# Splitting the last tile's final normalisation and its store across GpSimd, ScalarE and VectorE, and reordering the closing norm steps

A Trainium2 kernel in raw Bass, reviewed for correctness before it was run.

## The reference

~~~python
import jax, jax.numpy as jnp
from jax import lax
import numpy as np
D_MODEL = 1024
BATCH = 1
SEQ = 1024
DEPTH = 1
DEC_BATCH = 8
DEC_SEQ = 4
PAST_LEN = 2048
PAGE_SIZE = 128
N_META = 16
RET_HEADS = 4
RET_DK = 128
RET_DV = 128
RET_CHUNK = 128
MLA_HEADS = 4
Q_LORA = 384
KV_LORA = 256
QK_NOPE = 128
QK_ROPE = 64
V_DIM = 128
D_FF = 2816
CONV_W = 3
ATTN_BLOCK = 128
ROPE_THETA = 10000.0
EPS = 1e-6
RET_W = RET_HEADS * RET_DV
MLA_W = MLA_HEADS * V_DIM
MIX_W = RET_W + MLA_W
SOFTMAX_SCALE = (QK_NOPE + QK_ROPE) ** -0.5
IN_WIDTHS = (RET_HEADS * RET_DK, RET_HEADS * RET_DK, RET_W, RET_W, Q_LORA, KV_LORA, QK_ROPE)
IN_W = sum(IN_WIDTHS)
IN_SPLITS = tuple(int(s) for s in np.cumsum(IN_WIDTHS)[:-1])
kernel_name = 'hybrid_retention_mla_convffn_step'
def rmsnorm(x, g):
    xf = x.astype(jnp.float32)
    y = xf * lax.rsqrt(jnp.mean(xf * xf, axis=-1, keepdims=True) + EPS)
    return (y * g.astype(jnp.float32)).astype(x.dtype)
def rope(x, pos):
    d = x.shape[-1]
    inv = ROPE_THETA ** (-jnp.arange(0, d, 2, dtype=jnp.float32) / d)
    ang = pos.astype(jnp.float32)[:, None] * inv[None, :]
    cos = jnp.cos(ang)[:, None, :]
    sin = jnp.sin(ang)[:, None, :]
    xf = x.astype(jnp.float32)
    x1, x2 = xf[..., : d // 2], xf[..., d // 2:]
    return jnp.concatenate([x1 * cos - x2 * sin, x1 * sin + x2 * cos], axis=-1).astype(x.dtype)
def retention_log_decay():
    return jnp.log1p(-jnp.exp2(-5.0 - jnp.arange(RET_HEADS, dtype=jnp.float32)))
def mixer_inputs(h, pos, w_in, g_q, w_uq, g_kv, w_uk):
    B, T, _ = h.shape
    z = h @ w_in
    q_r, k_r, v_r, g_r, c_q, c_kv, k_pe = jnp.split(z, IN_SPLITS, axis=-1)
    q_r = rope(q_r.reshape(B, T, RET_HEADS, RET_DK), pos)
    k_r = rope(k_r.reshape(B, T, RET_HEADS, RET_DK), pos) * (RET_DK ** -0.5)
    v_r = v_r.reshape(B, T, RET_HEADS, RET_DV)
    q = (rmsnorm(c_q, g_q) @ w_uq).reshape(B, T, MLA_HEADS, QK_NOPE + QK_ROPE)
    q_pe = rope(q[..., QK_NOPE:], pos)
    q_lat = jnp.einsum('bthn,chn->bthc', q[..., :QK_NOPE], w_uk)
    c_kv = rmsnorm(c_kv, g_kv)
    k_pe = rope(k_pe[:, :, None, :], pos)[:, :, 0, :]
    return q_r, k_r, v_r, g_r, q_lat, q_pe, c_kv, k_pe
def retention_chunk(state, q, k, v, log_gamma):
    L = q.shape[1]
    n = jnp.arange(L, dtype=jnp.float32)
    diff = n[:, None] - n[None, :]
    decay = jnp.where(diff >= 0, jnp.exp(log_gamma[:, None, None] * jnp.maximum(diff, 0.0)), 0.0)
    qf, kf, vf = q.astype(jnp.float32), k.astype(jnp.float32), v.astype(jnp.float32)
    scores = jnp.einsum('blhd,bmhd->bhlm', qf, kf) * decay[None]
    inner = jnp.einsum('bhlm,bmhe->blhe', scores, vf)
    q_dec = qf * jnp.exp((n + 1.0)[:, None] * log_gamma[None, :])[None, :, :, None]
    cross = jnp.einsum('blhd,bhde->blhe', q_dec, state)
    k_dec = kf * jnp.exp((L - 1.0 - n)[:, None] * log_gamma[None, :])[None, :, :, None]
    new_state = jnp.exp(L * log_gamma)[None, :, None, None] * state + jnp.einsum('blhd,blhe->bhde', k_dec, vf)
    return new_state, inner + cross
def retention_prompt(q, k, v, log_gamma):
    B, T = q.shape[0], q.shape[1]
    state0 = jnp.zeros((B, RET_HEADS, RET_DK, RET_DV), jnp.float32)
    state, o_meta = retention_chunk(state0, q[:, :N_META], k[:, :N_META], v[:, :N_META], log_gamma)
    nc = (T - N_META) // RET_CHUNK
    def to_chunks(a):
        return a[:, N_META:].reshape(B, nc, RET_CHUNK, a.shape[2], a.shape[3]).swapaxes(0, 1)
    def step(s, xs):
        return retention_chunk(s, xs[0], xs[1], xs[2], log_gamma)
    state, o = lax.scan(step, state, (to_chunks(q), to_chunks(k), to_chunks(v)))
    o = o.swapaxes(0, 1).reshape(B, nc * RET_CHUNK, RET_HEADS, RET_DV)
    return jnp.concatenate([o_meta, o], axis=1), state
def mla_attend(q_lat, q_pe, segments):
    qf = q_lat.astype(jnp.float32)
    pf = q_pe.astype(jnp.float32)
    scores = []
    for c_kv, k_pe, mask in segments:
        s = (jnp.einsum('bqhc,bkc->bhqk', qf, c_kv.astype(jnp.float32))
             + jnp.einsum('bqhr,bkr->bhqk', pf, k_pe.astype(jnp.float32))) * SOFTMAX_SCALE
        scores.append(jnp.where(mask, s, -jnp.inf))
    p = jax.nn.softmax(jnp.concatenate(scores, axis=-1), axis=-1)
    out = 0.0
    start = 0
    for c_kv, _, _ in segments:
        n = c_kv.shape[1]
        out = out + jnp.einsum('bhqk,bkc->bqhc', p[..., start:start + n], c_kv.astype(jnp.float32))
        start += n
    return out
def mla_prompt(q_lat, q_pe, c_kv, k_pe):
    B, T = q_lat.shape[0], q_lat.shape[1]
    mpos = jnp.arange(N_META)
    out_meta = mla_attend(q_lat[:, :N_META], q_pe[:, :N_META],
                          ((c_kv[:, :N_META], k_pe[:, :N_META], mpos[None, :] <= mpos[:, None]),))
    nb = (T - N_META) // ATTN_BLOCK
    kpos = jnp.arange(T)
    qb = q_lat[:, N_META:].reshape(B, nb, ATTN_BLOCK, MLA_HEADS, KV_LORA).swapaxes(0, 1)
    pb = q_pe[:, N_META:].reshape(B, nb, ATTN_BLOCK, MLA_HEADS, QK_ROPE).swapaxes(0, 1)
    starts = N_META + jnp.arange(nb) * ATTN_BLOCK
    def block(args):
        ql, qp, s0 = args
        qpos = s0 + jnp.arange(ATTN_BLOCK)
        return mla_attend(ql, qp, ((c_kv, k_pe, kpos[None, :] <= qpos[:, None]),))
    out = lax.map(block, (qb, pb, starts))
    out = out.swapaxes(0, 1).reshape(B, nb * ATTN_BLOCK, MLA_HEADS, KV_LORA)
    return jnp.concatenate([out_meta, out], axis=1)
def mixer_output(o_r, g_r, o_lat, w_uv, w_out):
    B, T = g_r.shape[0], g_r.shape[1]
    of = o_r.astype(jnp.float32)
    of = of * lax.rsqrt(jnp.mean(of * of, axis=-1, keepdims=True) + EPS)
    ret = of.reshape(B, T, RET_W) * jax.nn.silu(g_r.astype(jnp.float32))
    mla = jnp.einsum('bthc,chv->bthv', o_lat, w_uv.astype(jnp.float32)).reshape(B, T, MLA_W)
    return jnp.concatenate([ret, mla], axis=-1).astype(w_out.dtype) @ w_out
def conv_ffn(h, buf, w_up, conv_w, conv_b, w_down):
    u = h @ w_up
    T = u.shape[1]
    up = jnp.concatenate([buf.astype(u.dtype), u], axis=1)
    c = conv_b
    for j in range(CONV_W):
        c = c + conv_w[j] * up[:, j:j + T]
    a, g = jnp.split(c, 2, axis=-1)
    y = (jax.nn.silu(g) * a) @ w_down
    return y, up[:, up.shape[1] - (CONV_W - 1):]
def setup_inputs(seed: int = 0) -> dict:
    key = jax.random.key(seed)
    ks = jax.random.split(key, 24)
    n_pages = PAST_LEN // PAGE_SIZE
    n_used = DEC_BATCH * n_pages
    n_pool = n_used + n_used // 4
    def nrm(k, shape, scale=1.0):
        return jax.random.normal(k, shape, jnp.float32) * scale
    page_table = jax.random.permutation(ks[6], n_pool)[:n_used].reshape(DEC_BATCH, n_pages).astype(jnp.int32)
    return {
        'x_prompt': nrm(ks[0], (BATCH, SEQ, D_MODEL)),
        'x_sample': nrm(ks[1], (DEC_BATCH, DEC_SEQ, D_MODEL)),
        'cache_kv_latent': nrm(ks[2], (DEPTH, n_pool, PAGE_SIZE, KV_LORA)),
        'cache_k_rope': nrm(ks[3], (DEPTH, n_pool, PAGE_SIZE, QK_ROPE)),
        'state_retention': nrm(ks[4], (DEPTH, DEC_BATCH, RET_HEADS, RET_DK, RET_DV), 0.3),
        'state_ffn_conv': nrm(ks[5], (DEPTH, DEC_BATCH, CONV_W - 1, 2 * D_FF)),
        'page_table': page_table,
        'meta_tokens': nrm(ks[7], (N_META, D_MODEL)),
        'g_mix': 1.0 + nrm(ks[8], (DEPTH, D_MODEL), 0.01),
        'w_in': nrm(ks[9], (DEPTH, D_MODEL, IN_W), D_MODEL ** -0.5),
        'g_q': 1.0 + nrm(ks[10], (DEPTH, Q_LORA), 0.01),
        'w_uq': nrm(ks[11], (DEPTH, Q_LORA, MLA_HEADS * (QK_NOPE + QK_ROPE)), Q_LORA ** -0.5),
        'g_kv': 1.0 + nrm(ks[12], (DEPTH, KV_LORA), 0.01),
        'w_uk': nrm(ks[13], (DEPTH, KV_LORA, MLA_HEADS, QK_NOPE), KV_LORA ** -0.5),
        'w_uv': nrm(ks[14], (DEPTH, KV_LORA, MLA_HEADS, V_DIM), KV_LORA ** -0.5),
        'w_out': nrm(ks[15], (DEPTH, MIX_W, D_MODEL), MIX_W ** -0.5),
        'g_ffn': 1.0 + nrm(ks[16], (DEPTH, D_MODEL), 0.01),
        'w_up': nrm(ks[17], (DEPTH, D_MODEL, 2 * D_FF), D_MODEL ** -0.5),
        'conv_w': nrm(ks[18], (DEPTH, CONV_W, 2 * D_FF), CONV_W ** -0.5),
        'conv_b': nrm(ks[19], (DEPTH, 2 * D_FF), 0.01),
        'w_down': nrm(ks[20], (DEPTH, D_FF, D_MODEL), D_FF ** -0.5),
        'g_final': 1.0 + nrm(ks[21], (D_MODEL,), 0.01),
    }
def reference(x_prompt, x_sample, cache_kv_latent, cache_k_rope, state_retention, state_ffn_conv,
              page_table, meta_tokens, g_mix, w_in, g_q, w_uq, g_kv, w_uk, w_uv, w_out,
              g_ffn, w_up, conv_w, conv_b, w_down, g_final):
    B = x_prompt.shape[0]
    hp = jnp.concatenate([jnp.broadcast_to(meta_tokens.astype(x_prompt.dtype)[None], (B, N_META, D_MODEL)),
                          x_prompt], axis=1)
    Tp = hp.shape[1]
    pos_p = jnp.arange(Tp)
    hs = x_sample
    DB, Ls = hs.shape[0], hs.shape[1]
    past_len = page_table.shape[1] * PAGE_SIZE
    pos_s = past_len + jnp.arange(Ls)
    log_gamma = retention_log_decay()
    past_mask = jnp.ones((Ls, past_len), dtype=bool)
    self_mask = jnp.tril(jnp.ones((Ls, Ls), dtype=bool))
    kv_p, pe_p, ret_p, conv_p = [], [], [], []
    kv_s, pe_s, ret_s, conv_s = [], [], [], []
    for l in range(DEPTH):
        a = rmsnorm(hp, g_mix[l])
        q_r, k_r, v_r, g_r, q_lat, q_pe, c_kv, k_pe = mixer_inputs(a, pos_p, w_in[l], g_q[l], w_uq[l], g_kv[l], w_uk[l])
        o_r, st = retention_prompt(q_r, k_r, v_r, log_gamma)
        o_lat = mla_prompt(q_lat, q_pe, c_kv, k_pe)
        hp = hp + mixer_output(o_r, g_r, o_lat, w_uv[l], w_out[l])
        f, buf = conv_ffn(rmsnorm(hp, g_ffn[l]), jnp.zeros((B, CONV_W - 1, 2 * D_FF), hp.dtype),
                          w_up[l], conv_w[l], conv_b[l], w_down[l])
        hp = hp + f
        kv_p.append(c_kv)
        pe_p.append(k_pe)
        ret_p.append(st.astype(state_retention.dtype))
        conv_p.append(buf.astype(state_ffn_conv.dtype))
        a = rmsnorm(hs, g_mix[l])
        q_r, k_r, v_r, g_r, q_lat, q_pe, c_kv, k_pe = mixer_inputs(a, pos_s, w_in[l], g_q[l], w_uq[l], g_kv[l], w_uk[l])
        st, o_r = retention_chunk(state_retention[l].astype(jnp.float32), q_r, k_r, v_r, log_gamma)
        past_kv = cache_kv_latent[l][page_table].reshape(DB, past_len, KV_LORA)
        past_pe = cache_k_rope[l][page_table].reshape(DB, past_len, QK_ROPE)
        o_lat = mla_attend(q_lat, q_pe, ((past_kv, past_pe, past_mask), (c_kv, k_pe, self_mask)))
        hs = hs + mixer_output(o_r, g_r, o_lat, w_uv[l], w_out[l])
        f, buf = conv_ffn(rmsnorm(hs, g_ffn[l]), state_ffn_conv[l], w_up[l], conv_w[l], conv_b[l], w_down[l])
        hs = hs + f
        kv_s.append(c_kv)
        pe_s.append(k_pe)
        ret_s.append(st.astype(state_retention.dtype))
        conv_s.append(buf.astype(state_ffn_conv.dtype))
    y_prompt = rmsnorm(hp[:, N_META:], g_final)
    y_sample = rmsnorm(hs, g_final)
    return (y_prompt, y_sample,
            jnp.stack(kv_p), jnp.stack(pe_p), jnp.stack(ret_p), jnp.stack(conv_p),
            jnp.stack(kv_s), jnp.stack(pe_s), jnp.stack(ret_s), jnp.stack(conv_s))
_drawn_inputs = setup_inputs
def setup_inputs(seed=0):
    import zlib
    import numpy as np
    out = dict(_drawn_inputs(seed))
    spreads = {}
    factors = {'cache_k_rope': 4.216,
     'g_mix': 3.979,
     'g_q': 8.0,
     'g_kv': 5.921,
     'g_ffn': 5.739,
     'conv_b': 8.0,
     'g_final': 5.492}
    for name, (base, spread) in spreads.items():
        noise = np.random.default_rng([zlib.crc32(name.encode()), seed]).standard_normal(out[name].shape)
        drawn = base * np.exp(spread * noise) if base else spread * noise
        out[name] = __import__('jax').numpy.asarray(drawn.astype(out[name].dtype))
    for name, factor in factors.items():
        out[name] = (out[name] * factor).astype(out[name].dtype)
    return out
~~~

## The kernel before

This version passed the check below.

Parts that the change does not touch are left out, as marked.

~~~python
import math
from collections import namedtuple
from contextlib import ExitStack, contextmanager
import numpy as np
import concourse.bass as bass
from concourse import mybir
F32 = mybir.dt.float32
F32R = mybir.dt.float32r
I32 = mybir.dt.int32
ALU = mybir.AluOpType
ACT = mybir.ActivationFunctionType
AX_X = mybir.AxisListType.X
P = 128
D = 1024
KD = D // P
DEC_B, DEC_T, META, SEQ = 8, 4, 16, 1024
NS = DEC_B * DEC_T
T0 = NS + META
TOK = T0 + SEQ
PROMPT0 = NS
TP = META + SEQ
NT = 1 + SEQ // P
H, DK = 4, 128
QL, KVL, RO = 384, 256, 64
QK = DK + RO
F = 2816
NF = F // P
PAST, PAGE = 2048, 128
NPAGE = PAST // PAGE
EPS = 1e-6
SCALE = float(QK) ** -0.5
GAMMA = [1.0 - 2.0 ** (-5 - h) for h in range(H)]
SCRATCH = {}
MASKED = -1.0e30
COLS = [(0, 358), (358, 358), (716, 356)]
LEAD = 2
FCOLS = [(0, 354), (354, 352), (706, 352)]
# ... lines 38 to 43 left out
class Kit:
# ... lines 45 to 48 left out
    def sb(self, ctx, name, shape, dt=F32):
        return ctx.enter_context(self.nc.sbuf_tensor("s_" + name, list(shape), dt))
    def sb_right(self, ctx, name, shape, dt=F32):
        return ctx.enter_context(self.nc.sbuf_tensor("s_" + name, list(shape), dt, side="right"))
    def ps(self, ctx, name, banks):
        return ctx.enter_context(self.nc.psum_tensor("p_" + name, [P, banks, 512], F32))
    def sem(self, name):
        if self.phase_sems is None:
            return self.whole.enter_context(self.nc.semaphore(name))
        handle = self.nc.alloc_semaphore(name=name)
# ... lines 59 to 61 left out
    def phase(self):
# ... lines 63 to 77 left out
        for h in sems:
            self.nc.release_semaphore(h)
# ... lines 80 to 94 left out
class NormTurn:
# ... lines 96 to 125 left out
    def norm(self, dve, j):
# ... lines 127 to 129 left out
        dve.reciprocal(self.rs[0:n, j:j + 1], self.sd[0:n, j:j + 1]).then_inc(self.inverted, 1)
        dve.wait_ge(self.inverted, j + 1)
        if j >= 2:
            dve.wait_ge(self.turned, 2 * (j - 1))
        dve.scalar_tensor_tensor(out=self.xn[0:n, j % 2, :], in0=self.source(j), scalar=self.rs[0:n, j:j + 1],
                                 in1=self.g_all[0:n, :], op0=ALU.mult, op1=ALU.mult).then_inc(self.normed, 1)
    def turn(self, pe, j):
        n = rows(j)
        pe.wait_ge(self.normed, j + 1)
        for b in range(2):
            if j >= 2:
# ... lines 141 to 161 left out
GROUPS = [("kv", 2432, 320), ("cq", 2048, 384), ("q", 0, 512), ("k", 512, 512), ("v", 1024, 512), ("g", 1536, 512)]
# ... lines 163 to 170 left out
HIGH = 64
FULL = 2
# ... lines 173 to 209 left out
def input_projection(kit, x, t, load_x, ident, xh, xl, gkv_row, gq_row, spill, outs, early, stored):
    nc = kit.nc
    with ExitStack() as c:
# ... lines 213 to 260 left out
        NG = len(GROUPS)
# ... lines 262 to 286 left out
        with nc.Block() as block:
            @block.sync
            def _(sp):
# ... lines 290 to 307 left out
                for i in range(total):
                    g, j = divmod(i, NT)
                    if i + 3 < NT:
                        sp.wait_ge(norm.normed, i + 1)
                        load_x(sp, xt, i + 3, x_loaded[i % 3])
                    if j == 0 and g + 1 < NG:
# ... lines 314 to 321 left out
                    if i == (NG - 1) * NT:
                        lo_done(sp, NG - 1, KD - 1)
                        sp.wait_ge(z_ready, NT * (NG - 1) + 1)
                        sp.wait_ge(norm.normed, NT)
                        for s in range(3):
                            sp.wait_ge(stored[s], 16 * issued[2 * NT - 3 + s])
                        early.load_tables(sp)
                        for tile in range(3):
# ... lines 330 to 333 left out
                    if j == 0 and g >= FULL:
                        for h in range(2):
                            sp.dma_start(spill[name][0:T0, 256 * h:256 * h + 256],
                                         st[HIGH * h:HIGH * h + T0, i % 3, 0:256]).then_inc(stored[i % 3], 16)
                    else:
                        sp.dma_start(spill[name][c0:c0 + n, :], st[0:n, i % 3, 0:w]).then_inc(stored[i % 3], 16)
                    if name == "kv":
                        store_rows(sp, j, outs["kv_s"], outs["kv_p"], st[:, i % 3, 0:KVL], stored[i % 3])
                        store_rows(sp, j, outs["pe_s"], outs["pe_p"], st[:, i % 3, KVL:KVL + RO], stored[i % 3])
            @block.gpsimd
            def _(pool):
# ... lines 345 to 354 left out
                for i in range(total):
                    g, j = divmod(i, NT)
                    if rotary(g):
# ... lines 358 to 362 left out
                        pool.wait_ge(pooled, r + 1)
                        pool.wait_ge(stored[i % 3], 16 * issued[i - 3])
                        dec = tabs["decay"][0:n, 0 if GROUPS[g][0] == "q" else 1, min(j, 1), 0:heads]
                        pool.tensor_tensor(st[0:n, i % 3, 0:w].rearrange("p (h d) -> p h d", h=heads),
# ... lines 367 to 372 left out
            def _(act):
                def hi_part(g, k):
# ... lines 375 to 377 left out
                    elif k == 0:
                        act.wait_ge(w_loaded, 16 * g)
                        if g >= 2:
                            act.wait_ge(z_ready, NT * (g - 1))
                    act.activation(w_hi[:, g % 2, k, 0:w], w_raw[:, k, 0:w], ACT.Copy).then_inc(hi_split, 1)
                def sums(j):
                    act.wait_ge(x_loaded[j % 3], 16 * (j // 3 + 1) + (16 if j % 3 == 0 else 0))
# ... lines 385 to 397 left out
                for i in range(total):
# ... lines 399 to 403 left out
                    if name in ("kv", "cq"):
# ... lines 405 to 411 left out
                        act.activation(sd[0:n, i:i + 1], ss[0:n, i:i + 1], ACT.Sqrt, bias=eps[0:n, :],
                                       scale=1.0 / width).then_inc(rooted, 1)
                    elif not rotary(g):
                        act.wait_ge(z_ready, i + 1)
                        act.wait_ge(stored[i % 3], 16 * issued[i - 3])
                        n, w = reach(g, j)
                        act.activation(st[0:n, i % 3, 0:w], banks[0:n, i % 4, 0:w],
                                       ACT.Copy if name == "v" else ACT.Silu).then_inc(staged_act, 1)
                    if part_of(g, j) is not None:
                        hi_part(g + 1, part_of(g, j))
# ... lines 422 to 424 left out
            def _(dve):
# ... lines 426 to 445 left out
                for i in range(total):
# ... lines 447 to 451 left out
                    if name in ("kv", "cq"):
                        width, gain = (KVL, gkv) if name == "kv" else (QL, gq)
                        dve.wait_ge(rooted, i + 1)
                        dve.reciprocal(rs[0:n, i:i + 1], sd[0:n, i:i + 1]).then_inc(inverted, 1)
                        if i >= 3:
                            dve.wait_ge(stored[i % 3], 16 * issued[i - 3])
                        dve.wait_ge(inverted, i + 1)
                        m = dve.scalar_tensor_tensor(out=st[0:n, i % 3, 0:width], in0=z[:, 0:width],
                                                     scalar=rs[0:n, i:i + 1], in1=gain[0:n, :],
# ... lines 461 to 523 left out
def latent_retention(kit, t, spill, x, ident, w_uv, w_uk, kn, vt, qn, qp, kp, early, ip_stored, ip_issued,
                     state_in, state_out_p, state_out_s, mh, ml, mh_rest):
    nc = kit.nc
    NZ, NC = 3, 3
    with ExitStack() as c:
# ... lines 529 to 553 left out
        S = {n: kit.sem("lp_" + n) for n in (
            "w_uk", "turned", "turn_a", "turn_b", "proj", "proj_out", "pe_ready", "rotated", "added",
            "rturned", "r_out", "v_zero", "k_hi", "q_hi", "q_lo")}
        R = {n: kit.sem("rt_" + n) for n in (
# ... lines 558 to 563 left out
        OWN = 2 * H
# ... lines 565 to 580 left out
        with nc.Block() as block:
# ... lines 582 to 646 left out
            def _(act):
                def turn_out(j):
                    n, c0 = rows(j), col0(j)
                    act.wait_ge(S["turned"], 2 * j + 1)
                    act.activation(zf[:, 0:4, c0:c0 + n], turn_b[:, 0, :].rearrange("p (k d) -> p k d", k=4)[:, :, 0:n],
                                   ACT.Copy).then_inc(S["turn_a"], 1)
                    act.wait_ge(S["turned"], 2 * j + 2)
                    act.activation(kp[:, 0, c0:c0 + n], turn_b[:, 1, P:P + n], ACT.Copy).then_inc(S["k_hi"], 1)
                def items_out(j, place):
                    for n in items_of(j, place):
# ... lines 657 to 662 left out
                        to = (kn if kind == "k" else qn)[:, h, cols[0]:cols[0] + cols[1]]
                        act.activation(to, item_bank(n)[:, 0:cols[1]], ACT.Copy).then_inc(S["proj_out"], 1)
                def q_part(j):
                    act.wait_ge(R["turned"], 2 * j + 1)
# ... lines 667 to 671 left out
                def norm_part(j):
# ... lines 673 to 681 left out
                    act.activation(sd[0:n, j, :], ss[0:n, j, :], ACT.Sqrt, bias=eps[0:n, :], scale=1.0 / DK
                                   ).then_inc(R["rooted"], 1)
                def hi_part(j):
                    n, c0 = rows(j), col0(j)
# ... lines 686 to 709 left out
            def _(dve):
# ... lines 711 to 751 left out
                def keep_part(j):
# ... lines 753 to 756 left out
                    dve.tensor_tensor(pt[0:n, j % 2, :, 0:n], heads(score_b[0:n, :])[:, :, 0:n],
                                      keep[0:n, min(j, 1), :, 0:n], ALU.mult).then_inc(R["kept"], 1)
                def state_part(j):
                    dve.wait_ge(R["state_done"], j + 1)
# ... lines 761 to 770 left out
                def own_part(i):
# ... lines 772 to 774 left out
                    dve.scalar_tensor_tensor(out=part, in0=part, scalar=GAMMA[h] ** DEC_T,
                                             in1=own_bank(i).rearrange("p (b d) -> p b d", b=4),
                                             op0=ALU.mult, op1=ALU.add).then_inc(R["own_set"], 1)
                def gate_part(j):
                    n = rows(j)
                    dve.wait_ge(R["rooted"], j + 1)
                    dve.reciprocal(rs[0:n, j, :], sd[0:n, j, :]).then_inc(R["inverted"], 1)
                    if j >= 2:
                        dve.wait_ge(R["back"], j - 1)
                    dve.wait_ge(R["inverted"], j + 1)
                    dve.tensor_tensor(og[0:n, j % 2], heads(out_b[0:n, 0, :]),
                                      rs[0:n, j, :].unsqueeze(2).to_broadcast([n, H, DK]), ALU.mult
# ... lines 787 to 971 left out
GB = 4
QR = 32
NPG = 8
BP = 4
NBLOCK = DEC_B * NPAGE // (GB * BP)
PAGES = NBLOCK * BP
GBLOCKS = NPAGE // BP
PAGE_KV = GB * KVL
PAGE_W = GB * (KVL + RO)
KEYS_W = (KVL // P) * GB * PAGE + GB // 2 * PAGE
# ... lines 982 to 1015 left out
def attention(kit, t, x, spill, ident, w_uk, w_uv, qn_s, qp_s, kn, vt, qn, qp, kp, mh, ml, room, pages):
# ... lines 1017 to 1019 left out
    NI = len(items)
    with ExitStack() as c:
# ... lines 1022 to 1055 left out
        S = {n: kit.sem("pa_" + n) for n in (
            "causal", "zero", "meta", "meta_out", "scored", "masked", "max_a", "max_b", "max_c", "exped", "sum_a",
            "sum_b", "scaled", "out_done", "hi_out", "lo_out")}
        R = {n: kit.sem("da_" + n) for n in (
# ... lines 1060 to 1081 left out
        for k in range(NI):
# ... lines 1083 to 1086 left out
            B = block_at(k, 1)
# ... lines 1088 to 1168 left out
        with nc.Block() as block:
# ... lines 1170 to 1284 left out
            def _(dve):
                def copy(dst, src):
                    return dve.tensor_copy(dst, src)
                def max_part(i):
# ... lines 1289 to 1300 left out
                    if len(parts) == 2:
                        most = mx[0:nq, i, 2:3]
                        dve.tensor_tensor(most, mx[0:nq, i, 0:1], mx[0:nq, i, 1:2], ALU.max).then_inc(S["max_b"], 1)
                        dve.wait_ge(S["max_b"], last_tiles(i))
                    dve.tensor_scalar(mx[0:nq, i, 3:4], most, -SCALE, None, ALU.mult).then_inc(S["max_c"], 1)
                def scale_part(i):
                    j, nq = items[i][0], geometry(i)[1]
# ... lines 1308 to 1315 left out
                    p = pr[0:nq, i % 2, NS:T0 + P * j]
                    dve.tensor_scalar(p, p, sm[0:nq, i, 3:4], None, ALU.mult).then_inc(S["scaled"], 1)
                def lo_part(i):
                    h, (q0, nq, _) = items[i][1], geometry(i)
# ... lines 1320 to 1322 left out
                def block_max(B):
# ... lines 1324 to 1341 left out
                    dve.wait_ge(R["max_d"], B + 1)
                    dve.tensor_scalar(dmx[:, B, 4:5], dmx[:, B, 3:4], -SCALE, None, ALU.mult).then_inc(R["max_e"], 1)
                def block_sum(B):
                    g, r = divmod(B, GBLOCKS)
# ... lines 1346 to 1355 left out
                    dve.scalar_tensor_tensor(out=dsm[:, B, 4:5], in0=dsm[:, B - 1, 4:5], scalar=dsm[:, B, 2:3],
                                             in1=part, op0=ALU.mult, op1=ALU.add).then_inc(R["sum_b"], 1)
                    if last_of_group(B):
                        dve.wait_ge(R["sum_b"], B + 1)
                        dve.reciprocal(dsm[:, B, 5:6], dsm[:, B, 4:5]).then_inc(R["sum_c"], 1)
                def take_part(B):
# ... lines 1362 to 1368 left out
                    dve.scalar_tensor_tensor(out=total[:], in0=total[:], scalar=dsm[:, B, 2:3], in1=misc,
                                             op0=ALU.mult, op1=ALU.add).then_inc(R["taken"], 1)
                    if last_of_group(B):
                        dve.wait_ge(R["taken"], B + 1)
                        dve.wait_ge(R["sum_c"], g + 1)
                        if g:
                            dve.wait_ge(filled, place["close", g - 1] + 1)
                        dve.tensor_scalar(ol[:], total[:], dsm[:, B, 5:6], None, ALU.mult).then_inc(R["normed"], 1)
                def heads_lo(g):
                    dve.wait_ge(R["hi_out"], g + 1)
# ... lines 1379 to 1400 left out
                for k in range(NI):
# ... lines 1402 to 1407 left out
                    B = block_at(k, 1)
# ... lines 1409 to 1429 left out
            def _(pe):
# ... lines 1431 to 1435 left out
                def meta_part():
                    q = slice(col0(NT - 1), col0(NT - 1) + P)
                    for h in range(H):
                        out = block_b[:, 0, h * META:(h + 1) * META]
                        if h:
                            pe.wait_ge(S["meta"], h)
                        score(out, h, q, slice(NS, T0)).then_inc(S["meta"], 1)
                def score_part(i):
                    h, (q0, nq, _) = items[i][1], geometry(i)
# ... lines 1445 to 1474 left out
                def fill(n):
# ... lines 1476 to 1514 left out
                    elif kind == "close":
                        pe.wait_ge(R["normed"], fills[n][1] + 1)
                        for cc in range(2):
                            m = pe.transpose(out[:, cc * P:(cc + 1) * P], ol[:, cc * P:(cc + 1) * P], ident[:])
# ... lines 1519 to 1600 left out
                for k in range(NI):
# ... lines 1602 to 1612 left out
                    B = block_at(k, 1)
# ... lines 1614 to 1636 left out
UW = DEC_B * (DEC_T + 2)
UALL = UW + LEAD + SEQ
UC = UALL - 2
HALF = 532
PIECE = HALF // 2
HF = NF // 2
FIRST_REST = PIECE - NS
SECOND = UW + FIRST_REST + PIECE
UWIDE = SECOND + HALF
# ... lines 1646 to 1687 left out
def output_projection(kit, c, x, xs, xp, mh, ml, room, ident, par, h_rows, all_banks):
# ... lines 1689 to 1706 left out
    NB = 25
# ... lines 1708 to 1712 left out
    FIRST_TILES, USED = 5, NS + LEAD + SEQ
# ... lines 1714 to 1768 left out
    def scalar(act):
# ... lines 1770 to 1774 left out
        for g in range(2):
            for k in range(KD):
                act.wait_ge(w_in[2 * k // KD], 16 * (g + 1))
                act.activation(w_split[g][:, 0, k, :], w_cols[:, k, :], ACT.Copy).then_inc(hi_split, 1)
        all_split(act, 1)
        for j in range(NT - 1):
# ... lines 1781 to 1878 left out
def conv_ffn(kit, x, y, xs, xp, ident, xh, xl, xh_at, xl_at, par, h_rows, a_rows, ys, yp, room):
    nc = kit.nc
    NO = 2 + 2 * DEC_B
    PAIRS = NF // 2
    NR, NL = 4, 4
    SIDE = 4 * KD * TOK
    with ExitStack() as c:
# ... lines 1886 to 1916 left out
        kb = over_t.take("fd_kb", [P, HF, 512])
        rows_b = over_t.take("fd_rows_b", [NO, 2048])
        state_rows = [rows_a, rows_b, rows_c]
        banks = kit.ps(c, "ff", 8)
        op, token_sums, op_sync, op_scalar, op_gpsimd, op_vector, op_tensor = output_projection(
            kit, c, x, xs, xp, xh, xl, room, ident, par, h_rows, banks)
        norm = op.norm
        STRIPS, STATE_BANKS, SUM_BANKS = 6, (4, 5, 7), (7, 6)
        NBATCH = 2 * NF // 4
        S = {n: kit.sem("ff_" + n) for n in (
            "wd", "pad", "eps_set", "pick", "hi", "lo", "sums", "zero",
            "t_four", "t_hi", "t_lo",
            "c_a1", "c_a2", "c_g1", "c_g2", "m1", "m5", "m6", "m3", "m7", "m2", "m4",
            "ua1", "ua2", "ug1", "ug2", "ua1b", "ua2b", "ug2b",
            "par_a", "par_g", "kept_a", "kept_g", "tap2_a", "tap2_g", "tap1_a", "tap1_g", "conv_a", "conv_g",
            "silu", "act", "a_stored", "few_set", "few_done",
            "h_in", "g_in", "hi_a", "hi_w", "lo_a", "lo_w", "joined", "stepped", "tiled", "added",
            "st_turned", "st_out", "quads_set", "few_summed", "few_added",
            "sq_a", "sq_b", "based", "rooted", "inverted", "normed", "stored")}
        kab_in = [kit.sem(f"fd_kab{i}") for i in range(HF)]
        lane_in = [[kit.sem(f"fd_lane{i}_{s}") for s in range(NL)] for i in range(3)]
        S["wa"], S["wg"] = room.wa, room.wg
        K = ("a", "g")
        PRODUCTS = ("m1", "m5", "m6", "m3", "m7", "m2", "m4")
        w_up, w_down = x["w_up"][0], x["w_down"][0]
        def wait_past(eng, sem, count):
            if not isinstance(count, int) or count > 0:
                eng.wait_ge(sem, count)
        def splits(n):
            return 4 * n if isinstance(n, int) and n <= 2 else n * 7 - 6
        def plain(n):
            return isinstance(n, int) and n < 2
        def bank_pair(b):
            return banks[:, b:b + 2, 0:PIECE]
        def x_pair(m):
            return bank_pair(2 * m)
        def plain_banks(n):
            return {"a1": 2 * n, "a2": 4, "g1": 2 * (1 - n), "g2": 6}
        Y_PAIR = bank_pair(4)
# ... lines 1956 to 1974 left out
        STEPS = [(p, t) for p in range(7) for t in range(HF)]
# ... lines 1976 to 2006 left out
        def piece(p, m):
            row, half = {0: (0, 0), 1: (4, 1), 2: (0, 1), 3: (0, 1), 4: (4, 1), 5: (0, 0), 6: (4, 0)}[p]
            return row + m, half
        def y_part(tile, half):
            return y_acc[:, tile, half * 512:(half + 1) * 512]
        with nc.Block() as block:
            @block.sync
            def _(sp):
# ... lines 2015 to 2087 left out
                sp.wait_ge(S["m4"], NF - 2)
                for i in range(HF, HF + NL):
                    load_lanes(i)
                sp.dma_start(hs[:], h_rows[0:NS, :]).then_inc(S["h_in"], 16)
                for tile in range(KD):
                    sp.dma_start(y_acc[:, tile, :], h_rows[T0 + P * tile:T0 + P * (tile + 1), :]).then_inc(S["h_in"], 16)
                sp.dma_start(g_final[:], x["g_final"].partition_broadcast(P)).then_inc(S["g_in"], 16)
                sp.wait_ge(S["st_out"], NBATCH)
                for n, buf in enumerate(state_rows):
                    c0, c1 = n * 2048, min((n + 1) * 2048, 2 * F)
                    sp.dma_start(y["ffn_conv_prompt"][0, 0][:, c0:c1], buf[0:2, 0:c1 - c0]).then_inc(S["stored"], 16)
                    sp.dma_start(y["ffn_conv_sample"][0].rearrange("b r f -> (b r) f")[:, c0:c1],
                                 buf[2:NO, 0:c1 - c0]).then_inc(S["stored"], 16)
                for i in range(HF + NL, len(STEPS)):
                    load_lanes(i)
                    if i == 2 * HF + NL:
                        sp.wait_ge(S["normed"], 1)
                        sp.dma_start(ys, hs[:]).then_inc(S["stored"], 16)
                for tile in range(KD):
                    sp.wait_ge(S["normed"], tile + 2)
                    sp.dma_start(yp[P * tile:P * (tile + 1), :], y_acc[:, tile, :]).then_inc(S["stored"], 16)
                sp.wait_ge(S["stored"], 16 * (2 * len(state_rows) + 1 + KD))
            @block.gpsimd
            def _(pool):
                def sums(n):
                    done = splits(n)
                    base = (n - 2) * 4
                    pool.wait_ge(S["wa"], n * 16 + 16)
                    pool.wait_ge(S["wg"], n * 16 + 16)
                    wait_past(pool, S["lo"], splits(n))
                    pool.tensor_tensor(chain, A21, A22, ALU.add).then_inc(S["sums"], 1)
                    pool.wait_ge(S["lo"], done + 2)
                    pool.tensor_tensor(chain, chain, A11, ALU.subtract).then_inc(S["sums"], 1)
                    pool.wait_ge(S["sums"], base + 2)
                    pool.wait_ge(S["lo"], done + 3)
                    pool.tensor_tensor(chain, A12, chain, ALU.subtract).then_inc(S["sums"], 1)
                    pool.tensor_tensor(A21, A11, A21, ALU.subtract).then_inc(S["sums"], 1)
                def params(n, m, i):
                    kd, ch = K[i], n + NF * i
                    wait_past(pool, S["conv_" + kd], n)
# ... lines 2128 to 2166 left out
                params(0, 0, 1)
                keep(0, 0)
                params(1, 1, 0)
                keep(0, 1)
                params(1, 1, 1)
                sums(2)
                keep(1, 0)
                keep(1, 1)
                params(2, 0, 0)
                params(2, 0, 1)
                step(2, 0)
                step(3, 1)
                with pool.Fori(2, PAIRS - 1) as it:
                    step(it * 2, 0)
                    step(it * 2 + 1, 1)
                step(NF - 2, 0)
                keep(NF - 1, 0)
                keep(NF - 1, 1)
            @block.scalar
            def _(act):
                def hi_part(n, p):
                    if plain(n):
                        act.wait_ge(S["wa" if p < 2 else "wg"], n * 16 + 16)
                        if n == 1 and p == 3:
                            act.wait_ge(S["c_g2"], 1)
                    else:
                        if p in (0, 5, 6):
                            act.wait_ge(S["wa" if p != 6 else "wg"], n * 16 + 16)
                        elif p < 4:
                            act.wait_ge(S["sums"], (n - 2) * 4 + p)
                        else:
                            act.wait_ge(S["sums"], (n - 2) * 4 + 4)
                        if isinstance(n, int) and n == 2:
                            if p in (0, 1):
                                act.wait_ge(S["c_a2"], 1)
                            elif p == 2:
                                act.wait_ge(S["c_g2"], 1)
# ... lines 2204 to 2207 left out
                        else:
                            act.wait_ge(S[PRODUCTS[p]], n - 2)
                    act.activation(rhi[:, slot(n, p), :], split_source(n, p), ACT.Copy).then_inc(S["hi"], 1)
                def first_out(n, m, i):
                    kd = K[i]
# ... lines 2213 to 2223 left out
                def second_out(n, m, i):
# ... lines 2225 to 2232 left out
                    wait_past(act, S["kept_" + kd], n)
                    act.activation(second(i), pair, ACT.Copy).then_inc(S["ua2" if i == 0 else "ug2"], 1)
                def tap2(n, m, i):
                    kd, tap = K[i], now[:, m, i, :]
# ... lines 2237 to 2262 left out
                def t_hi(b):
# ... lines 2264 to 2269 left out
                    act.wait_ge(op.t_pad, 2)
                    act.activation(th[:, b], t_raw[:, b], ACT.Copy).then_inc(S["t_hi"], 1)
                def step(n, m, q):
                    silu(n - 1)
# ... lines 2274 to 2284 left out
                def split_d(i):
# ... lines 2286 to 2289 left out
                    operand_ready(act, i, "a")
                    act.activation(ah[:, i % NR, :], a_operand(i), ACT.Copy).then_inc(S["hi_a"], 1)
                    operand_ready(act, i, "w")
                    act.activation(wh[:, i % NR, :], w_operand(i), ACT.Copy).then_inc(S["hi_w"], 1)
                def state_out(b):
                    if b == 0:
# ... lines 2296 to 2298 left out
                    act.activation(state_rows[b // 4][:, (b % 4) * 512:(b % 4 + 1) * 512],
                                   banks[0:NO, STATE_BANKS[b % 3], :], ACT.Copy).then_inc(S["st_out"], 1)
                squares = [0, 0]
                def square(r, part, total, sem):
                    k = 0 if sem == "sq_a" else 1
                    if sum(squares):
                        act.wait_ge(S["sq_a"], squares[0])
                        act.wait_ge(S["sq_b"], squares[1])
                    act.activation(junk[0:r, :], part, ACT.Square, accum_out=total).then_inc(S[sem], 1)
                    squares[k] += 1
                def root(k, r, col):
                    act.wait_ge(S["sq_a"], k + 1)
                    act.wait_ge(S["based"], k + 1)
                    act.activation(sd[0:r, col:col + 1], ss_a[0:r, col:col + 1], ACT.Sqrt, bias=eb[0:r, col:col + 1],
                                   scale=1.0 / D).then_inc(S["rooted"], 1)
                op_scalar(act)
                act.wait_ge(op.ready, 2 * NT)
# ... lines 2316 to 2379 left out
                        square(NS, hs[:, 512:], ss_b[0:NS, KD:KD + 1], "sq_b")
                        square(NS, hs[:, 0:512], ss_a[0:NS, KD:KD + 1], "sq_a")
                    if i == HF + 10:
                        root(0, NS, KD)
                    for p in (3, 4, 5):
                        m = i - HF * (p + 1) - 5
                        if 0 <= m < 4:
                            tile, half = piece(p, m)
                            act.wait_ge(S["added"], 4 * p + m + 1)
                            if p < 5:
                                square(P, y_part(tile, half), ss_b[:, tile:tile + 1], "sq_b")
                            else:
                                square(P, y_part(tile, half), ss_a[:, tile:tile + 1], "sq_a")
                                root(tile + 1, P, tile)
                for m in range(4):
                    act.wait_ge(S["added"], 24 + m + 1)
                    square(P, y_part(4 + m, 0), ss_a[:, 4 + m:5 + m], "sq_a")
                    root(5 + m, P, 4 + m)
            @block.vector
            def _(dve):
                def lo_part(n, p):
                    dve.wait_ge(S["hi"], splits(n) + p + 1)
                    s = slot(n, p)
                    dve.tensor_tensor(rlo[:, s, :], split_source(n, p), rhi[:, s, :].bitcast(F32), ALU.subtract
                                      ).then_inc(S["lo"], 1)
                def t_four():
                    b21 = (slice(None), slice(4, 8), slice(0, HALF))
                    dve.tensor_tensor(t_raw[:, 3], xh[b21].bitcast(F32), t_raw[:, 1], ALU.subtract
                                      ).then_inc(S["t_four"], 1)
                    dve.wait_ge(S["t_four"], 1)
                    dve.tensor_tensor(t_raw[:, 3], t_raw[:, 3], xl[b21].bitcast(F32), ALU.add).then_inc(S["t_four"], 1)
                def t_lo(b):
                    dve.wait_ge(S["t_hi"], b + 1)
                    if b == 0:
                        dve.wait_ge(op.t_set, 15)
                    if b == 1:
                        dve.wait_ge(S["t_four"], 1)
# ... lines 2417 to 2439 left out
                def gate(n):
                    dve.wait_ge(S["silu"], n + 1)
                    dve.wait_ge(S["conv_a"], n + 1)
                    dve.tensor_tensor(cv[:, 0, :], cv[:, 0, :], cv[:, 1, :], ALU.mult).then_inc(S["act"], 1)
                def step(n, m):
                    gate(n - 1)
# ... lines 2446 to 2488 left out
                def lo_a(i):
                    dve.wait_ge(S["hi_a"], i + 1)
                    dve.tensor_tensor(al[:, i % NR, :], a_operand(i), ah[:, i % NR, :].bitcast(F32), ALU.subtract
                                      ).then_inc(S["lo_a"], 1)
                def lo_w(i):
                    dve.wait_ge(S["hi_w"], i + 1)
                    dve.tensor_tensor(wl[:, i % NR, :], w_operand(i), wh[:, i % NR, :].bitcast(F32), ALU.subtract
                                      ).then_inc(S["lo_w"], 1)
                def add_piece(p, m):
                    tile, half = piece(p, m)
                    part = y_part(tile, half)
                    if p or m:
                        dve.wait_ge(S["added"], 4 * p + m)
                    dve.tensor_tensor(part, banks[:, 4 * (p % 2) + m, :], part, ALU.add).then_inc(S["added"], 1)
                def base_part(k, r, col):
                    dve.wait_ge(S["sq_b"], k + 1)
                    dve.tensor_scalar(eb[0:r, col:col + 1], ss_b[0:r, col:col + 1], 1.0 / D, EPS, ALU.mult, ALU.add
                                      ).then_inc(S["based"], 1)
                def norm_rows(k, r, col, rows_to):
                    dve.wait_ge(S["rooted"], k + 1)
                    dve.reciprocal(rs[0:r, col:col + 1], sd[0:r, col:col + 1]).then_inc(S["inverted"], 1)
                    dve.wait_ge(S["inverted"], k + 1)
                    dve.scalar_tensor_tensor(out=rows_to, in0=rows_to, scalar=rs[0:r, col:col + 1], in1=g_final[0:r, :],
                                             op0=ALU.mult, op1=ALU.mult).then_inc(S["normed"], 1)
                op_vector(dve)
                lo_part(0, 0)
                norm.norm(dve, NT - 1)
                lo_part(0, 1)
                lo_part(0, 2)
                token_sums(dve, NT - 2)
                norm.lo(dve, NT - 2)
                lo_part(0, 3)
                token_sums(dve, NT - 1)
                norm.lo(dve, NT - 1)
                dve.wait_ge(S["pad"], 1)
                t_lo(0)
                for p in range(3):
                    lo_part(1, p)
                t_four()
                taps(0, 0, 0)
                t_lo(1)
# ... lines 2530 to 2565 left out
                for i in range(5, len(STEPS)):
# ... lines 2567 to 2578 left out
                            part = hs[:, half * 512:(half + 1) * 512]
                            dve.tensor_tensor(part, banks[0:NS, SUM_BANKS[half], :], part, ALU.add
                                              ).then_inc(S["few_added"], 1)
                    if i == HF + 8:
                        base_part(0, NS, KD)
                    if i == HF + 12:
                        dve.wait_ge(S["g_in"], 16)
                        norm_rows(0, NS, KD, hs[:])
                    if p and 4 <= t < 8:
                        if t == 4:
                            dve.wait_ge(S["stepped"], p * HF)
                        add_piece(p - 1, t - 4)
                    for ahead in (3, 4):
                        m = i - HF * (ahead + 1) - 6
                        if 0 <= m < 4:
                            tile = piece(ahead, m)[0]
                            base_part(1 + tile, P, tile)
                    m = i - HF * 6 - 7
                    if 0 <= m < 4:
                        norm_rows(1 + m, P, m, y_acc[:, m, :])
                for m in range(4):
                    dve.wait_ge(S["tiled"], m + 1)
                    add_piece(6, m)
                    if m:
                        norm_rows(4 + m, P, 3 + m, y_acc[:, 3 + m, :])
                norm_rows(8, P, 7, y_acc[:, 7, :])
            @block.tensor
            def _(pe):
                def passes(out, s, hi_cols, lo_cols, first, last):
                    for k in range(4):
                        ks_ = slice(k * P, (k + 1) * P)
                        pe.matmul(out, rhi[:, s, ks_], hi_cols(k), start=first and k == 0, stop=False,
                                  skip_group_check=True)
                        pe.matmul(out, rhi[:, s, ks_], lo_cols(k), start=False, stop=False, skip_group_check=True)
                        mm = pe.matmul(out, rlo[:, s, ks_], hi_cols(k), start=False, stop=last and k == 3,
                                       skip_group_check=True)
                    return mm
                def plain_part(n, i, half):
                    name = K[i] + str(half + 1)
                    at = plain_banks(n)[name]
                    if n:
                        pe.wait_ge(S[{"a1": "ug1", "a2": "ua2", "g1": "ua1", "g2": "ug2"}[name]], 1)
                    for kb_ in range(2):
                        p = 2 * i + kb_
# ... lines 2623 to 2690 left out
                def sum_few():
# ... lines 2692 to 2694 left out
                    for half in range(2):
                        pe.matmul(banks[0:NS, SUM_BANKS[half], :], pick[:, half, :], quads[:], start=True, stop=True
                                  ).then_inc(S["few_summed"], 1)
                def tile_passes(i, m, first, last):
                    p = STEPS[i][0]
                    r = i % NR
# ... lines 2701 to 2726 left out
                TAIL = len(STEPS) - 3
                for i in range(TAIL):
# ... lines 2729 to 2747 left out
                    if i == 9:
                        sum_few()
                pe.wait_ge(S["lo_a"], len(STEPS))
                pe.wait_ge(S["lo_w"], len(STEPS))
                for m in range(4):
                    for i in range(TAIL, len(STEPS)):
                        mm = tile_passes(i, m, False, i == len(STEPS) - 1)
                    mm.then_inc(S["tiled"], 1)
def layer(nc, x, t, y):
    h_rows = nc.dram_tensor("h_rows", [TOK, D], F32, **SCRATCH).ap()
    a_rows = nc.dram_tensor("a_rows", [F, SEQ], F32, **SCRATCH).ap()
    spill = {n: nc.dram_tensor("z_" + n, [TOK, w], F32, **SCRATCH).ap() for n, _, w in GROUPS}
# ... lines 2760 to 2863 left out
_INS = ["x_prompt", "x_sample", "cache_kv_latent", "cache_k_rope", "state_retention", "state_ffn_conv",
        "page_table", "meta_tokens", "g_mix", "w_in", "g_q", "w_uq", "g_kv", "w_uk", "w_uv", "w_out",
        "g_ffn", "w_up", "conv_w", "conv_b", "w_down", "g_final"]
_OUTS = [("y_prompt", (1, SEQ, D)), ("y_sample", (DEC_B, DEC_T, D)),
# ... lines 2868 to 2871 left out
def kernel(**inputs):
# ... lines 2873 to 2877 left out
    aps = {n: nc.dram_tensor("in_" + n, a.shape, mybir.dt.from_np(a.dtype), kind="ExternalInput").ap()
           for n, a in arrays.items()}
    outs = {n: nc.dram_tensor("out_" + n, s, F32, kind="ExternalOutput").ap() for n, s in _OUTS}
# ... lines 2881 to 2884 left out
~~~

## The change

The end of the feed-forward phase is a serial chain on VectorE: add the last products, normalise tile by tile, store. The change shortens it by treating the last tile in halves. The right half is complete long before the left, so GpSimd multiplies it by `g_final` early, and ScalarE applies the reciprocal root as a per-partition scale while VectorE normalises only the left half. Each half is stored as soon as it is ready, and the other tiles' normalisations move so that they fill VectorE's waits for the last products.

~~~diff
--- before.py
+++ after.py
@@ -1931,9 +1931,9 @@
             "par_a", "par_g", "kept_a", "kept_g", "tap2_a", "tap2_g", "tap1_a", "tap1_g", "conv_a", "conv_g",
             "silu", "act", "a_stored", "few_set", "few_done",
             "h_in", "g_in", "hi_a", "hi_w", "lo_a", "lo_w", "joined", "stepped", "tiled", "added",
             "st_turned", "st_out", "quads_set", "few_summed", "few_added",
-            "sq_a", "sq_b", "based", "rooted", "inverted", "normed", "stored")}
+            "sq_a", "sq_b", "based", "rooted", "inverted", "normed", "stored", "g_half", "half")}
         kab_in = [kit.sem(f"fd_kab{i}") for i in range(HF)]
         lane_in = [[kit.sem(f"fd_lane{i}_{s}") for s in range(NL)] for i in range(3)]
         S["wa"], S["wg"] = room.wa, room.wg
         K = ("a", "g")
@@ -2102,12 +2102,17 @@
                     load_lanes(i)
                     if i == 2 * HF + NL:
                         sp.wait_ge(S["normed"], 1)
                         sp.dma_start(ys, hs[:]).then_inc(S["stored"], 16)
-                for tile in range(KD):
+                for tile in range(KD - 1):
                     sp.wait_ge(S["normed"], tile + 2)
                     sp.dma_start(yp[P * tile:P * (tile + 1), :], y_acc[:, tile, :]).then_inc(S["stored"], 16)
-                sp.wait_ge(S["stored"], 16 * (2 * len(state_rows) + 1 + KD))
+                last = slice(P * (KD - 1), P * KD)
+                sp.wait_ge(S["half"], 1)
+                sp.dma_start(yp[last, 512:], y_part(KD - 1, 1)).then_inc(S["stored"], 16)
+                sp.wait_ge(S["normed"], KD + 1)
+                sp.dma_start(yp[last, 0:512], y_part(KD - 1, 0)).then_inc(S["stored"], 16)
+                sp.wait_ge(S["stored"], 16 * (2 * len(state_rows) + 2 + KD))
             @block.gpsimd
             def _(pool):
                 def sums(n):
                     done = splits(n)
@@ -2181,8 +2186,12 @@
                     step(it * 2 + 1, 1)
                 step(NF - 2, 0)
                 keep(NF - 1, 0)
                 keep(NF - 1, 1)
+                pool.wait_ge(S["sq_b"], 1 + KD)
+                pool.wait_ge(S["g_in"], 16)
+                pool.tensor_tensor(y_part(KD - 1, 1), y_part(KD - 1, 1), g_final[:, 512:], ALU.mult
+                                   ).then_inc(S["g_half"], 1)
             @block.scalar
             def _(act):
                 def hi_part(n, p):
                     if plain(n):
@@ -2394,8 +2403,12 @@
                 for m in range(4):
                     act.wait_ge(S["added"], 24 + m + 1)
                     square(P, y_part(4 + m, 0), ss_a[:, 4 + m:5 + m], "sq_a")
                     root(5 + m, P, 4 + m)
+                act.wait_ge(S["g_half"], 1)
+                act.wait_ge(S["inverted"], KD + 1)
+                act.activation(y_part(KD - 1, 1), y_part(KD - 1, 1), ACT.Copy, scale=rs[:, KD - 1:KD]
+                               ).then_inc(S["half"], 1)
             @block.vector
             def _(dve):
                 def lo_part(n, p):
                     dve.wait_ge(S["hi"], splits(n) + p + 1)
@@ -2503,13 +2516,13 @@
                 def base_part(k, r, col):
                     dve.wait_ge(S["sq_b"], k + 1)
                     dve.tensor_scalar(eb[0:r, col:col + 1], ss_b[0:r, col:col + 1], 1.0 / D, EPS, ALU.mult, ALU.add
                                       ).then_inc(S["based"], 1)
-                def norm_rows(k, r, col, rows_to):
+                def norm_rows(k, r, col, rows_to, gain=g_final):
                     dve.wait_ge(S["rooted"], k + 1)
                     dve.reciprocal(rs[0:r, col:col + 1], sd[0:r, col:col + 1]).then_inc(S["inverted"], 1)
                     dve.wait_ge(S["inverted"], k + 1)
-                    dve.scalar_tensor_tensor(out=rows_to, in0=rows_to, scalar=rs[0:r, col:col + 1], in1=g_final[0:r, :],
+                    dve.scalar_tensor_tensor(out=rows_to, in0=rows_to, scalar=rs[0:r, col:col + 1], in1=gain[0:r, :],
                                              op0=ALU.mult, op1=ALU.mult).then_inc(S["normed"], 1)
                 op_vector(dve)
                 lo_part(0, 0)
                 norm.norm(dve, NT - 1)
@@ -2593,16 +2606,16 @@
                         if 0 <= m < 4:
                             tile = piece(ahead, m)[0]
                             base_part(1 + tile, P, tile)
                     m = i - HF * 6 - 7
-                    if 0 <= m < 4:
+                    if 0 <= m < 2:
                         norm_rows(1 + m, P, m, y_acc[:, m, :])
                 for m in range(4):
+                    norm_rows(3 + m, P, 2 + m, y_acc[:, 2 + m, :])
                     dve.wait_ge(S["tiled"], m + 1)
                     add_piece(6, m)
-                    if m:
-                        norm_rows(4 + m, P, 3 + m, y_acc[:, 3 + m, :])
-                norm_rows(8, P, 7, y_acc[:, 7, :])
+                norm_rows(7, P, 6, y_acc[:, 6, :])
+                norm_rows(8, P, 7, y_part(7, 0), g_final[:, 0:512])
             @block.tensor
             def _(pe):
                 def passes(out, s, hi_cols, lo_cols, first, last):
                     for k in range(4):
~~~

## The check

The check is the build for the chip, then a run in the instruction-level simulator with its race detector on. The run must end, and the outputs must be finite and agree with the reference within bounds. The ways it can end:

A. it passes
B. a data race: two accesses to the same memory (SBUF, PSUM or DRAM) that nothing orders, a PSUM bank conflict among them
C. a semaphore race: a wait that different increments can meet, or an increment or clear that is not ordered with a wait and can change what the wait sees
D. deadlock or hang: instructions wait on each other for ever, whether the build finds the cycle, the simulator stops, or the run times out
E. NaN or inf turns up in an output or on the way
F. wrong values: finite, but they differ from the reference by more than the check allows
G. a read of memory that was never written or still holds another tile's data, or an access out of bounds
H. the build refuses the kernel: no space, an operand or instruction that the hardware rules do not allow, or a check of the builder such as low-precision accumulation
I. the chip stops the program with an error

## The review, before the run

**Right half of tile 7, `y_part(KD - 1, 1)`.** This is the riskiest buffer, because four parties now touch it.
- Its last VectorE write is `add_piece(4, 3)`, since `piece(4, 3)` is tile 7, half 1. That write brings `added` to 20.
- ScalarE squares it after `act.wait_ge(S["added"], 4 * p + m + 1)`, which is 20.
- `sq_b` counts one for the sample rows, four for p=3 and four for p=4, so 9 in all. The square of tile 7 is the ninth.
- GpSimd waits `pool.wait_ge(S["sq_b"], 1 + KD)`, also 9. Its in-place multiply therefore follows both the add and ScalarE's read.
- ScalarE then waits on `g_half`, and the store waits on `half`.
- p=5 and p=6 touch only half 0. The last `norm_rows` now names `y_part(7, 0)`, so VectorE no longer touches this half.

**`rs[:, KD - 1:KD]`.** It is written by the reciprocal in `norm_rows(8, P, 7, ...)`, the ninth increment of `inverted`. ScalarE waits for `KD + 1` = 9. VectorE only reads the column afterwards.

**`g_final`.** GpSimd waits `g_in` at 16, and one DMA feeds that semaphore. No write to it follows.

**Order of `norm_rows`.**
- The calls are k=0, then k=1 and 2 at i=73 and 74, then 3 to 6 in the closing loop, then 7 and 8. That is nine calls in order, with tile = k-1.
- k=3 and k=4 need `rooted` at 4 and 5. Those roots need `added` at 23 and 24, which the main loop reaches at i=72 and 73.
- k=5 needs `added` 25, from `add_piece(6, 0)` one trip earlier. k=6 needs 26, from m=1.
- k=7 and k=8 come after the loop and need 27 and 28.
- `based` is filled up to tile 7 by i=64. No wait points forward in VectorE's own program.

**Cycle check at the tail.** GpSimd needs only `sq_b` and `g_in`. ScalarE issues every root before it waits on `g_half` and `inverted`. VectorE does not wait on `half` or `g_half`. SP waits on both results last. GpSimd has no later work that this wait could hold up.

**Stores.**
- Tiles 0 to 6 wait `normed` at 2 to 8, then `half` at 1, then `normed` at 9.
- Six state stores, one `ys`, seven tiles and two halves make 16 DMAs. The wait is `2 * 3 + 2 + 8` = 16 times 16.
- The two half stores write disjoint columns of `yp`. Unordered column pieces are already written that way for `ffn_conv_prompt`.
- VectorE may work on columns 0 to 511 while the other half is being stored. The byte ranges in each partition are disjoint.

**PSUM.** VectorE still reads bank m after `tiled` reaches m+1, while TensorE is on the next bank. GpSimd's operands are all in SBUF.

**Instruction legality.** GpSimd `tensor_tensor` on fp32 SBUF operands is already used in this kernel. `ACT.Copy` with a `[128, 1]` scale is new in the visible code. The Trainium skill page "ScalarE: Activation LUTs" says that scale may be a per-partition pointer operand, and Copy keeps its default immediate bias. `gain[0:r, :]` on `g_final[:, 0:512]` gives [128, 512], matching `y_part(7, 0)`.

**Numerics.** (y·g)·rs replaces (y·rs)·g, a difference of rounding only. The squares are taken before g is applied, so the mean is unaffected. The halves are each scaled exactly once.

**Names and resources.** `g_half` and `half` are new keys. They raise the visible semaphores of this phase from 89 to 91, besides those of the output projection and the room, against 256 in hardware. `last` becomes a local name of the SP function, which would matter only if hidden lines there read an outer `last`.

**Least trusted place.** The ScalarE copy with a pointer scale, for build legality, and the three-engine hand-off it closes. The counts 9, 1 and 9 hold.

Chances: A 93%, B 2%, C 1%, D 1%, E 0.3%, F 0.7%, G 0.3%, H 1.5%, I 0.2%.

Forecast: A.

## The result

The version passed the check. It also gave the right result on a Trainium2 chip.

## Which parts matter

Each of these was run through the same check:

- the change without its part at lines 2106 to 2109 (from `for tile in range(KD):`) of the kernel before: failed with a data race ("RaceCondition: Single-core race (core 0) / READ(s_fd_y_10068) without proper synchronization with prior op WRITE(s_fd_y_10068) which is Activation instruction #1191, but this READ is only synchronized with Activation instructions through #1190. The current op is SDMA packets on HWDGE queue of SP (qSPDynamicHW) engines 0,1,2,3,4,5,6,7,8,9,10,11,12,13,14,15 (#623 on engine 0). / Prior Instruction I-12110 : ACT Activation wait:S[ff_inverted]>=9 out=[dt.float32@s_fd_y_10068_set+7680:[[8192, 128], [1, 512]]] in=[dt.float32@s_fd_y_10068_set+7680:[[8192, 128], ")
- the change without its part at lines 2185 to 2185 (from `@block.scalar`) of the kernel before: deadlocked ("DeadlockException: Deadlock detected! / simulate(): machine quiescent with 5 timeline(s) still parked — deadlock: /   core 0 I-10609: parked on SemWait { wait: SyncWait { sync_type: semaphore, id: 217, ant_name: Some("ff_half"), wait_mode: sem_ge_imm, wait_value: Some(1), wait_reg: None }, receive_overhead_ns: 0 }")
- the change without its part at lines 2398 to 2398 (from `@block.vector`) of the kernel before: deadlocked ("DeadlockException: Deadlock detected! / simulate(): machine quiescent with 5 timeline(s) still parked — deadlock: /   core 0 I-10609: parked on SemWait { wait: SyncWait { sync_type: semaphore, id: 217, ant_name: Some("ff_half"), wait_mode: sem_ge_imm, wait_value: Some(1), wait_reg: None }, receive_overhead_ns: 0 }")

## Why

**Why the right half of tile 7 is safe.** Three engines and the store's DMA touch `y_part(KD - 1, 1)` at the end, and each hand-off has a wait.
- VectorE's last write there is `add_piece(4, 3)`, which brings `added` to 4·4 + 3 + 1 = 20. ScalarE's square waits for that same count.
- That square is the ninth `sq_b`: one for the sample rows, four for p=3, four for p=4. GpSimd's `pool.wait_ge(S["sq_b"], 1 + KD)` asks for 9, so the in-place multiply comes after both the add and the square. Asking for 8 would have left the square of tile 7 unordered with the multiply (not run).
- ScalarE's copy waits on `g_half`, then on `act.wait_ge(S["inverted"], KD + 1)`. Nine calls of `norm_rows` each raise `inverted` once, and the ninth writes column 7 of `rs`. A wait of 8 would not have covered that column (not run).
- The DMA of this half waits on `half`, which the copy raises.

**What the run without the new stores shows.** The old loop waits `normed` at 9 for tile 7 and reads the whole row. `normed` comes from VectorE, which never waits for ScalarE's copy, so nothing orders that copy before the read.

The tool reported this pair. The Activation write waits `S[ff_inverted]>=9`, and the DMA read is "only synchronized with Activation instructions through #1190". Its offset +7680 is 7·1024 + 512, the start of the right half of tile 7.

**What the runs without the GpSimd or ScalarE part show.** Both ended with a timeline parked on `ff_half` at 1.
- The waiter, `sp.wait_ge(S["half"], 1)`, stands after SP's loop over tiles 0 to 6. The only increment of `half` is the copy at the end of ScalarE's program.
- Without the ScalarE part, that increment does not exist.
- Without the GpSimd part, the copy stands behind `act.wait_ge(S["g_half"], 1)`. The only increment of `g_half` would have been the last line of GpSimd's program.
- The message prints one of five parked timelines. That ScalarE is among them, parked on `g_half`, in the run without the GpSimd part follows from the code, not from the printed text.

In the full version these waits form no cycle. GpSimd needs `sq_b` and `g_in`; VectorE needs neither `g_half` nor `half`; ScalarE issues every root before its two new waits.

**Why the reordered norms hold.** `norm_rows(3 + m, ...)` now stands before `add_piece(6, m)`.
- For k=3 and 4 the roots need `added` at 23 and 24, already reached in the main loop.
- For k=5, at m=2, the root needs 25, which `add_piece(6, 0)` gave at m=0. For k=6, at m=3, it needs 26, given at m=1.
- k=7 and 8 follow the loop and need 27 and 28.

Moving the norms one tile further ahead would still find its adds done. Moving them two tiles ahead would put k=5 at m=0, before its add, and VectorE would wait, through ScalarE's root, for its own later add (not run).

**Numbers.** The last `norm_rows` is narrowed to `y_part(7, 0)` with `g_final[:, 0:512]`, so each half is scaled once. Leaving it on the full row would have written the right half from VectorE as well, unordered with ScalarE's copy (not run). The squares are taken before the gain, so the mean square is unchanged.

**Final wait.** Six state stores, one `ys`, seven tiles and two halves are 16 DMAs, matching `16 * (2 * len(state_rows) + 2 + KD)`.

**Not settled.** No run removes the reordering or the narrowed norm alone, and nothing shown says whether the new ending is faster.

## On a chip

The version also gave the right result on a Trainium2 chip, so for correctness that result leaves little open beyond other runs and inputs. Speed is not shown: by the Trainium skill's SBUF page, a GpSimd instruction that reads SBUF and a VectorE instruction with two SBUF inputs contend, and whichever starts second blocks until the first finishes; the new GpSimd multiply may meet such VectorE work.

## The review in hindsight

The forecast was right. The deciding step was following the right half of tile 7 through each owner: "The square of tile 7 is the ninth", then `inverted` at 9 for the ScalarE copy, then `half` for the store. The run without the new stores raced on exactly that buffer, which confirms that `normed` alone would not have covered it. The cycle check also chose the right places, since leaving out either the GpSimd or the ScalarE part left SP parked on `half`.

One detail is wrong. "k=5 needs `added` 25, from `add_piece(6, 0)` one trip earlier" should say two trips earlier, because k=5 runs at m=2 and that add at m=0. The conclusion stands, with more slack than stated. The doubt about the ScalarE copy with a pointer scale was closed by the build and the chip run.

## What to carry to other kernels

When part of a buffer moves to another engine, find every later reader that still waits only on the old writer's semaphore. Here the old store's wait on `normed` no longer covered the half written by ScalarE, and the run without the new stores raced. When a semaphore gets a new waiter, check that its increment can be reached and that each wait in front of that increment can be met: removing either link left SP waiting on `half` for ever.
